# A change to a kernel

A Trainium2 kernel in raw Bass for eight cores. Each change is traced through the code before it is run; then its result is given, and at the end why.

## The inputs

From the reference program:

~~~python
D_MODEL = 1024
BATCH = 1
SEQ = 1024
DEPTH = 1
DN_HEADS = 8
DN_HEAD_DIM = 128
DN_WIDTH = DN_HEADS * DN_HEAD_DIM
DN_CONV = 4
DN_CHUNK = 64
SB_HEADS = 8
SB_HEAD_DIM = 128
SB_WIDTH = SB_HEADS * SB_HEAD_DIM
SB_BLOCK = 128
D_FF = 2816
FFN_CONV = 3
EPS = 1e-6
DN_QKV_END = 3 * DN_WIDTH
DN_A_END = DN_QKV_END + DN_HEADS
DN_B_END = DN_A_END + DN_HEADS
DN_G_END = DN_B_END + DN_WIDTH
SB_QKV_END = DN_G_END + 3 * SB_WIDTH
IN_WIDTH = SB_QKV_END + 2 * D_MODEL
SPLIT_IDX = (DN_QKV_END, DN_A_END, DN_B_END, DN_G_END, SB_QKV_END)
kernel_name = 'hybrid_gdn_stickbreak_convffn'
_drawn_inputs = setup_inputs
def setup_inputs(seed: int = 0) -> dict:
    key = jax.random.key(seed)
    ks = jax.random.split(key, 20)
    L = DEPTH
    nrm = lambda k, shape, fan_in: jax.random.normal(k, shape, jnp.float32) * (fan_in ** -0.5)
    gain = lambda k, shape: 1.0 + 0.02 * jax.random.normal(k, shape, jnp.float32)
    x = jax.random.normal(ks[0], (BATCH, SEQ, D_MODEL), jnp.float32)
    norm1_w = gain(ks[1], (L, D_MODEL))
    w_in = nrm(ks[2], (L, D_MODEL, IN_WIDTH), D_MODEL)
    dn_conv_w = nrm(ks[3], (L, DN_CONV, 3 * DN_WIDTH), DN_CONV)
    dn_A_log = jnp.log(jax.random.uniform(ks[4], (L, DN_HEADS), jnp.float32, 1.0, 16.0))
    dt = jnp.exp(jax.random.uniform(ks[5], (L, DN_HEADS), jnp.float32, np.log(1e-3), np.log(1e-1)))
    dn_dt_bias = dt + jnp.log(-jnp.expm1(-dt))
    dn_norm_w = gain(ks[6], (L, DN_HEAD_DIM))
    w_proj_dn = nrm(ks[7], (L, DN_WIDTH, D_MODEL), DN_WIDTH)
    w_proj_sb = nrm(ks[8], (L, SB_WIDTH, D_MODEL), SB_WIDTH)
    w_out = nrm(ks[9], (L, D_MODEL, D_MODEL), D_MODEL)
    norm2_w = gain(ks[10], (L, D_MODEL))
    ffn_w_up = nrm(ks[11], (L, D_MODEL, 2 * D_FF), D_MODEL)
    ffn_conv_w = nrm(ks[12], (L, FFN_CONV, 2 * D_FF), FFN_CONV)
    ffn_w_down = nrm(ks[13], (L, D_FF, D_MODEL), D_FF)
    norm_f_w = gain(ks[14], (D_MODEL,))
    return {'x': x, 'norm1_w': norm1_w, 'w_in': w_in, 'dn_conv_w': dn_conv_w,
            'dn_A_log': dn_A_log, 'dn_dt_bias': dn_dt_bias, 'dn_norm_w': dn_norm_w,
            'w_proj_dn': w_proj_dn, 'w_proj_sb': w_proj_sb, 'w_out': w_out,
            'norm2_w': norm2_w, 'ffn_w_up': ffn_w_up, 'ffn_conv_w': ffn_conv_w,
            'ffn_w_down': ffn_w_down, 'norm_f_w': norm_f_w}
def setup_inputs(seed=0):
    import zlib
    import numpy as np
    out = dict(_drawn_inputs(seed))
    spreads = {}
    factors = {'norm1_w': 3.724, 'dn_norm_w': 8.0, 'norm2_w': 12.62, 'norm_f_w': 8.264}
    for name, (base, spread) in spreads.items():
        noise = np.random.default_rng([zlib.crc32(name.encode()), seed]).standard_normal(out[name].shape)
        drawn = base * np.exp(spread * noise) if base else spread * noise
        out[name] = __import__('jax').numpy.asarray(drawn.astype(out[name].dtype))
    for name, factor in factors.items():
        out[name] = (out[name] * factor).astype(out[name].dtype)
    return out
~~~

## The kernel

This version passes the check below. Parts that the changes do not touch are left out, as marked.

~~~python
from contextlib import ExitStack
import numpy as np
import concourse.bass as bass
from concourse import mybir
P = 128
CORES = 8
F32 = mybir.dt.float32
F32R = mybir.dt.float32r
BF16 = mybir.dt.bfloat16
ALU = mybir.AluOpType
ACT = mybir.ActivationFunctionType
EPS = 1e-6
BIG = 1e30
HEADS = 8
HALF = 512
LEVELS = 7
FFN_TAPS = 3
DN_TAPS = 4
HALO = FFN_TAPS - 1
OWN = P + HALO
QOWN = OWN + DN_TAPS - 1
# ... lines 22 to 25 left out
CHUNK_SLOT = LEVEL_SLOT + 2 * (LEVELS - 1)
# ... lines 27 to 29 left out
DN_V, DN_K, SB_V, SB_K = range(4)
DN_Q, DN_G, SB_Q = range(3)
BIG_UNITS, OWN_UNITS = 4, 3
OWN_RING = 3
# ... lines 34 to 42 left out
PART_SLOT = [t for t, parts in enumerate(PARTS_IN_SLOT) for _ in range(parts)]
# ... lines 44 to 47 left out
def delta_steps():
    pe = ["k0", "k1", "q", "gk0", "gk1", "gq", "v0", "v1", "kk0", "kk1", "qk", "y0", "y1"]
    act = ["sqk", "lnk", "sqq", "lnq", "rk", "ck", "kd0", "kd1", "eg", "eD", "eT", "vb0", "vb1"]
    dve = ["gk", "gc", "gq", "nb", "D0", "D1", "T", "L0", "L1", "at", "cq", "y0", "y1"]
    pool = [f"C{level}" for level in range(LEVELS)]
    for level in range(1, LEVELS):
        pe += [f"P{level}", f"X{level}", f"Y{level}"]
        act += [f"P{level}", f"K{level}"]
        dve += [f"X{level}", f"Y{level}"]
# ... lines 57 to 65 left out
SCANS = 4
# ... lines 67 to 76 left out
def build(nc, x_t, norm1, w_frame, w_own, w_ab, conv, a_log, dt_bias, dn_norm, w_tail, norm2,
          ffn_conv, norm_f, out):
    KB, T = x_t.shape[1], x_t.shape[2]
    D = KB * P
    TB = T // P
    FB = ffn_conv.shape[1] // 2
    SCALE = float(P) ** -0.5
    OWN_FIRST = T - OWN
    HKEYS = T - P
# ... lines 86 to 90 left out
    DOWN_RING = 3
    DOWN_LAG = 2
    whole = ExitStack()
    with whole:
        def sem(name):
            return whole.enter_context(nc.semaphore(name))
        def sb(name, shape, dt=F32, ctx=whole):
            return ctx.enter_context(nc.sbuf_tensor(name, shape, dt))
        identf, ones = sb("identf", [P, P]), sb("ones", [P, P])
        identb = sb("identb", [P, P], BF16)
        eps, eps_q = sb("eps", [P, 1]), sb("eps_q", [P, 1])
        n1_own = sb("n1_own", [P, KB, QOWN])
        x_own = sb("x_own", [P, KB, OWN])
        rstd_rows = sb("rstd_rows", [P, T])
        o_dn, o_sb = sb("o_dn", [P, HEADS, OWN]), sb("o_sb", [P, HEADS, OWN])
        w_raw = [sb(f"w_raw{i}", [P, KB, P]) for i in (0, 1)]
        w_hi = [sb(f"w_hi{i}", [P, KB, P], F32R) for i in (0, 1)]
        w_lo = [sb(f"w_lo{i}", [P, KB, P], F32R) for i in (0, 1)]
        wo = [sb(f"wo{i}", [P, KB, P]) for i in range(OWN_RING)]
        scratch = sb("scratch", [P, KB, T])
# ... lines 111 to 117 stand in the diff
        sv = sb("sv", [P, TB, P])
        keep, beta = C1, X
        aT = sb("aT", [P, TB, OWN])
        hkeep, hbeta = C0[0:HALO, 0:HKEYS], Y2[0:HALO, 0:HKEYS]
        nq, eg = sb("nq", [P, 2 * P]), sb("eg", [P, 2 * P])
        cq, decT = sb("cq", [P, 2 * P]), sb("decT", [P, 2 * P])
        pre_q, sig_o = sb("pre_q", [P, QOWN]), sb("sig_o", [P, OWN])
        ng = [sb(f"ng{i}", [P, OWN]) for i in (0, 1)]
        nsq = [sb(f"nsq{i}", [P, OWN]) for i in (0, 1)]
        S, rr, vnew = sb("S", [P, P]), sb("rr", [P, P]), sb("vnew", [P, P])
        osq = sb("osq", [P, OWN])
        orow = osq
        sums, logs, rows = sb("sums", [P, 2, TB]), sb("logs", [P, 2, TB]), sb("rows", [P, 3, TB])
        inv = sb("inv", [P, TB])
        G, BETA, NBEG, EGL, EGLAST = range(5)
        tab = sb("tab", [P, HEADS, 5, TB])
        cwt = sb("cwt", [P, HEADS, 3, DN_TAPS])
        dnw = sb("dnw", [P, 1])
        tri, pos_mask, neg_mask = sb("tri", [P, P]), sb("pos_mask", [P, P]), sb("neg_mask", [P, P])
        z_mask = sb("z_mask", [P, P], BF16)
        level_mask = sb("level_mask", [P, LEVELS, P], BF16)
        psum = whole.enter_context(nc.psum_tensor("psum", [P, 8, HALF], F32))
        gemm_bank = [psum[:, 0, :], psum[:, 1, :]]
        z_bank = psum[:, 2:4, :].rearrange("p b n -> p (b n)")
        z_pair = [psum[:, 2, :], psum[:, 3, :]]
# ... lines 143 to 148 stand in the diff
        hi_split, lo_split = sem("hi_split"), sem("lo_split")
        gemm_halves, gemm_read = sem("gemm_halves"), sem("gemm_read")
        own_landed = [sem(f"own_landed{i}") for i in range(OWN_RING)]
        own_done, own_read = sem("own_done"), sem("own_read")
        conv_taps, sigmoids, silus = sem("conv_taps"), sem("sigmoids"), sem("silus")
        delta_products, delta_act = sem("delta_products"), sem("delta_act")
        delta_vec, delta_pool = sem("delta_vec"), sem("delta_pool")
        attn_products, attn_act = sem("attn_products"), sem("attn_act")
        attn_vec, attn_pool = sem("attn_vec"), sem("attn_pool")
        gates_done, x_rstd = sem("gates_done"), sem("x_rstd")
        def chunk(n):
            return slice(n * P, (n + 1) * P)
        def halves(i):
            return slice(i * HALF, (i + 1) * HALF)
        def unit(h, u):
            return BIG_UNITS * h + u
        def own_unit(h, u):
            return OWN_UNITS * h + u
        def head_of(h, u):
            head = h - 1 if u == SB_K else h
            return head if 0 <= head < HEADS else None
# ... lines 170 to 183 left out
        def split_lo(pool, U):
# ... lines 185 to 187 left out
            pool.tensor_tensor(w_lo[U % 2][:, :, :], w_raw[U % 2][:, :, :],
                               w_hi[U % 2][:, :, :].bitcast(F32), ALU.subtract).then_inc(lo_split, 1)
        def splits_at(h, t):
            made = []
            for u in range(BIG_UNITS):
                if head_of(h, u) is None:
                    continue
                U = unit(head_of(h, u), u) + 2
# ... lines 196 to 198 left out
        def own_products(pe, O, width, act_rows, ks=range(8)):
# ... lines 200 to 203 left out
            for k in ks:
                mm = pe.matmul(own_bank(O, width), wo[O % OWN_RING][:, k, :], act_rows[:, k, QOWN - width:QOWN],
                               start=(k == 0), stop=(k == KB - 1))
            if ks[-1] == KB - 1:
                mm.then_inc(own_done, 1)
# ... lines 209 to 215 left out
        def pe_project(pe, h, t, n1_hi, n1_lo, rows_wait=None, between=None):
            for (u, half, k), slot in zip(PARTS, PART_SLOT):
# ... lines 218 to 224 left out
                U = unit(head_of(h, u), u)
# ... lines 226 to 233 left out
                for j, (w, a) in enumerate(((w_hi, n1_hi), (w_hi, n1_lo), (w_lo, n1_hi))):
                    mm = pe.matmul(gemm_bank[half], w[U % 2][:, k, :], a[:, k, halves(half)],
                                   start=(k == 0 and j == 0), stop=(k == KB - 1 and j == 2))
                if k == KB - 1:
                    mm.then_inc(gemm_halves, 1)
                if between is not None:
                    between(u, KB * half + k)
        CONVOLVED = {DN_V: (nv, "v", 2), DN_K: (nk, "k", 1)}
        def act_project(act, h, t):
            for (u, half), done in HALF_DONE.items():
                if u in CONVOLVED and t == done + 5:
                    y, name, _ = CONVOLVED[u]
# ... lines 246 to 249 left out
            for u, done in OWN_DONE.items():
                O = own_unit(h, u)
# ... lines 252 to 265 left out
        def normed(v, dst, products, width, signal):
            v.tensor_tensor(dst, products, rstd_rows[:, T - width:T], ALU.mult).then_inc(signal, 1)
        def vec_project(v, h, t):
            for (u, half), done in HALF_DONE.items():
# ... lines 270 to 272 left out
                U = unit(head, u)
                v.wait_ge(gemm_halves, 2 * U + half + 1)
                if u in CONVOLVED:
                    if half == 0 and (h or u == DN_K):
                        v.wait_ge(conv_taps, step(h, CONVS, "v13") if u == DN_K else step(h - 1, CONVS, "k13"))
                    dst = pre[:, DN_TAPS - 1 + half * HALF:DN_TAPS - 1 + (half + 1) * HALF]
                else:
                    if head:
                        v.wait_ge(attn_products, step(head - 1, A_PE, "v1" if u == SB_V else "hz"))
                    dst = (nsv if u == SB_V else nsk)[:, halves(half)]
                if U == 0:
                    v.wait_ge(x_rstd, half + 1)
                v.tensor_tensor(dst, gemm_bank[half], rstd_rows[:, halves(half)], ALU.mult).then_inc(gemm_read, 1)
            for u, done in OWN_DONE.items():
                O = own_unit(h, u)
# ... lines 288 to 294 left out
                else:
                    if h >= 2:
                        used = (delta_vec, step(h - 2, D_DVE, "no")) if u == DN_G else \
# ... lines 298 to 300 left out
            for (u, half), first in CONV_START.items():
                y, name, row = CONVOLVED[u]
                j = t - first
                if not 0 <= j < DN_TAPS or h == HEADS:
                    continue
                U = unit(h, u)
                if j == 0:
                    v.wait_ge(gemm_read, 2 * U + half + 1)
                    if h and half == 0:
                        v.wait_ge(*((delta_products, step(h - 1, D_PE, "v1")) if u == DN_V else
                                    (delta_act, step(h - 1, D_ACT, "ck"))))
                at = DN_TAPS - 1 - j + half * HALF
                conv_tap(v, y[:, halves(half)], pre[:, at:at + HALF], cwt[:, h, row, :], j,
# ... lines 314 to 320 left out
        def pool_project(pool, h, t):
            for (u, half), first in CONV_START.items():
                y, name, _ = CONVOLVED[u]
                if t == first + 4:
                    pool.wait_ge(sigmoids, step(h, SILUS, f"{name}{half}"))
                    pool.tensor_tensor(y[:, halves(half)], y[:, halves(half)], sig[:, halves(half)],
                                       ALU.mult).then_inc(silus, 1)
            if t == Q_CONV + 4:
                pool.wait_ge(sigmoids, step(h, SILUS, "q"))
                pool.tensor_tensor(nq[:, O0:2 * P], nq[:, O0:2 * P], sig_o[:, :], ALU.mult).then_inc(silus, 1)
            if t == G_SIG:
                pool.wait_ge(sigmoids, step(h, SILUS, "g"))
                pool.tensor_tensor(ng[h % 2][:, :], ng[h % 2][:, :], sig_o[:, :], ALU.mult).then_inc(silus, 1)
        def first(n):
            return slice(n * P // 2, (n + 1) * P // 2)
        def second(n):
            return slice(T // 2 + n * P // 2, T // 2 + (n + 1) * P // 2)
        def to_next(tile, level, r, dst):
            s = 1 << level
            if level == LEVELS - 1:
# ... lines 341 to 346 stand in the diff
            if LEVEL_SLOT <= t < CHUNK_SLOT:
                return 1 + (t - LEVEL_SLOT) // 2, (t - LEVEL_SLOT) % 2
            return None, None
        def chunk_at(t):
            if CHUNK_SLOT <= t < NORM_SLOT:
                return (t - CHUNK_SLOT) // 3, (t - CHUNK_SLOT) % 3
            return None, None
        OWN_COLS = {TB - 2: slice(O0, P), TB - 1: slice(P, 2 * P)}
        def pe_delta(pe, h, t):
            def turn(i, bank, src):
                for q in range(4):
                    tr = pe.transpose(bank[:, chunk(q)], src[:, chunk(4 * i + q)], identf[:, :])
                tr.then_inc(delta_products, 1)
            def as_rows(bank, table, chunks):
                for q, n in enumerate(chunks):
                    tr = pe.transpose(bank[:, chunk(q)], table[:, n:n + 1].to_broadcast([P, P]), identf[:, :])
                tr.then_inc(delta_products, 1)
            if t == 0:
                pe.wait_ge(silus, step(h, SILUS, "k1"))
                if h:
                    pe.wait_ge(attn_vec, step(h - 1, A_DVE, "ht"))
                    pe.wait_ge(attn_act, step(h - 1, A_ACT, "o"))
                for i in (0, 1):
                    turn(i, side_bank[i], nk)
            if t == 1:
                pe.wait_ge(silus, step(h, SILUS, "g"))
                if h:
                    pe.wait_ge(delta_vec, step(h - 1, D_DVE, "no"))
                    pe.wait_ge(delta_act, step(h - 1, D_ACT, "lno"))
                for q in (0, 1):
                    tr = pe.transpose(dbank[0][:, chunk(q)], nq[:, chunk(q)], identf[:, :])
                tr.then_inc(delta_products, 1)
            if t == 3:
                pe.wait_ge(delta_vec, step(h, D_DVE, "gk"))
# ... lines 381 to 383 left out
            if t == 5:
                pe.wait_ge(delta_vec, step(h, D_DVE, "gq"))
                as_rows(dbank[1], rows[:, 0, :], (TB - 2, TB - 1))
            if t == 6:
                for i in (0, 1):
                    pe.wait_ge(delta_act, step(h, D_ACT, f"kd{i}"))
                    turn(i, side_bank[i], nv)
            if t == 7:
                for i in (0, 1):
                    pe.wait_ge(delta_vec, step(h, D_DVE, f"D{i}"))
                    for q in range(4):
                        mm = pe.matmul(z_pair[i][:, chunk(q)], ck[:, chunk(4 * i + q)], ck[:, chunk(4 * i + q)],
                                       start=True, stop=True)
                    mm.then_inc(delta_products, 1)
            if t == 8:
                for n, cols in OWN_COLS.items():
                    mm = pe.matmul(dbank[0][:, 2 * P + cols.start:2 * P + cols.stop], ck[:, chunk(n)], nq[:, cols],
                                   start=True, stop=True)
                mm.then_inc(delta_products, 1)
            if t == 11:
                pe.wait_ge(delta_vec, step(h, D_DVE, "at"))
                pe.wait_ge(delta_act, step(h, D_ACT, "eg"))
                pe.wait_ge(delta_pool, step(h, D_POOL, "C0"))
                for i in (0, 1):
                    turn(i, dbank[i], C0)
            level, part = level_at(t)
            if part == 0:
                pe.wait_ge(delta_vec, step(h, D_DVE, f"Y{level - 1}" if level > 1 else "y1"))
                pe.wait_ge(delta_pool, step(h, D_POOL, f"C{level}"))
                if level > 1:
                    pe.wait_ge(delta_act, step(h, D_ACT, f"K{level - 1}"))
                y = Ys[(level - 1) % 2]
                for n in range(TB):
                    rows_, q = placed(n)
                    mm = pe.matmul(dbank[0][rows_, first(q)], Cs[level % 2][:, first(n)], y[:, second(n)], start=True, stop=True)
                mm.then_inc(delta_products, 1)
                for q in range(TB // 2):
                    tr = pe.transpose(dbank[1][:, chunk(q)], y[:, chunk(q)], identf[:, :])
                tr.then_inc(delta_products, 1)
# ... lines 423 to 430 stand in the diff
                pe.wait_ge(delta_vec, step(h, D_DVE, f"s{n - 1}" if n else "s_init"))
                pe.matmul(dbank[1][:, chunk(0)], ck[:, chunk(n)], S[:, :], start=True,
                          stop=True).then_inc(delta_products, 1)
            if part == 1:
                pe.wait_ge(delta_vec, step(h, D_DVE, f"r{n}"))
                if n == 0:
                    pe.wait_ge(delta_act, step(h, D_ACT, f"K{LEVELS - 1}"))
                pe.matmul(dbank[1][:, chunk(1)], Y[:, chunk(n)], rr[:, :], start=True,
                          stop=True).then_inc(delta_products, 1)
            if part == 2:
                pe.wait_ge(delta_act, step(h, D_ACT, f"vn{n}"))
                if n in OWN_COLS:
                    cols = OWN_COLS[n]
                    pe.matmul(dbank[0][:, cols], S[:, :], cq[:, cols], start=True, stop=False)
                    mm = pe.matmul(dbank[0][:, cols], vnew[:, :], decT[:, cols], start=False, stop=True)
                if n < TB - 1:
                    mm = pe.matmul(dbank[1][:, chunk(2)], kd[:, chunk(n)], vnew[:, :], start=True, stop=True)
                mm.then_inc(delta_products, 1)
            if t == NORM_SLOT + 1:
                pe.wait_ge(delta_act, step(h, D_ACT, "sqo"))
                pe.matmul(dbank[1][:, 0:OWN], ones[:, :], osq[:, :], start=True,
                          stop=True).then_inc(delta_products, 1)
        def act_delta(act, h, t):
            def out(dst, src, func=ACT.Copy, **kw):
                return act.activation(dst, src, func, **kw)
            def col(table, n):
                return tab[:, h, table, n:n + 1]
            if t == 0:
                act.wait_ge(delta_products, step(h, D_PE, "k1"))
                for n in range(TB):
                    last = out(X[:, chunk(n)], side_bank[n // 4][:, chunk(n % 4)], ACT.Square, accum_out=sums[:, 1, n:n + 1])
                last.then_inc(delta_act, 1)
                act.wait_ge(delta_act, step(h, D_ACT, "sqk"))
                out(logs[:, 1, :], sums[:, 1, :], ACT.Ln, bias=eps[:, :]).then_inc(delta_act, 1)
            if t == 1:
                act.wait_ge(delta_products, step(h, D_PE, "q"))
                for n in (0, 1):
                    last = out(eg[:, chunk(n)], dbank[0][:, chunk(n)], ACT.Square, accum_out=sums[:, 0, n:n + 1])
                last.then_inc(delta_act, 1)
                act.wait_ge(delta_act, step(h, D_ACT, "sqq"))
                out(logs[:, 0, 0:2], sums[:, 0, 0:2], ACT.Ln, bias=eps_q[:, :], scale=float(P)).then_inc(delta_act, 1)
                act.wait_ge(delta_act, step(h, D_ACT, "lnk"))
                out(inv[:, :], logs[:, 1, :], ACT.Exp, scale=-0.5).then_inc(delta_act, 1)
            if t == 3:
                out(ck[:, :], nk[:, :]).then_inc(delta_act, 1)
                act.wait_ge(delta_vec, step(h, D_DVE, "nb"))
                for i in (0, 1):
                    for q in range(4):
                        n = 4 * i + q
                        last = out(kd[:, chunk(n)], side_bank[i][:, chunk(q)], scale=col(EGL, n))
                    last.then_inc(delta_act, 1)
            if t == 5:
                act.wait_ge(delta_products, step(h, D_PE, "gq"))
                out(eg[:, O0:2 * P], dbank[1][:, O0:2 * P], ACT.Exp).then_inc(delta_act, 1)
                act.wait_ge(delta_vec, step(h, D_DVE, "D1"))
                out(dec, dec, ACT.Exp, scale=-1.0).then_inc(delta_act, 1)
            if t == 6:
                act.wait_ge(delta_vec, step(h, D_DVE, "T"))
                out(decT[:, O0:2 * P], decT[:, O0:2 * P], ACT.Exp).then_inc(delta_act, 1)
                for i in (0, 1):
                    act.wait_ge(delta_products, step(h, D_PE, f"v{i}"))
                    for q in range(4):
                        n = 4 * i + q
                        last = out(vb[:, chunk(n)], side_bank[i][:, chunk(q)], scale=col(BETA, n))
                    last.then_inc(delta_act, 1)
# ... lines 496 to 506 stand in the diff
            if part == 1:
                act.wait_ge(delta_products, step(h, D_PE, f"vn{n}"))
                out(vnew[:, :], dbank[1][:, chunk(1)]).then_inc(delta_act, 1)
            if t == NORM_SLOT:
                act.wait_ge(delta_products, step(h, D_PE, f"ds{TB - 1}"))
                out(osq[:, :], dbank[0][:, O0:2 * P], ACT.Square).then_inc(delta_act, 1)
            if t == NORM_SLOT + 1:
                act.wait_ge(delta_products, step(h, D_PE, "ss"))
                out(orow[:, :], dbank[1][:, 0:OWN], ACT.Ln, bias=eps[:, :], scale=1.0 / P).then_inc(delta_act, 1)
                act.wait_ge(delta_act, step(h, D_ACT, "lno"))
                out(orow[:, :], orow[:, :], ACT.Exp, scale=-0.5).then_inc(delta_act, 1)
        def vec_delta(v, h, t):
            def col(table, n):
                return tab[:, h, table, n:n + 1]
            def with_norm(row, log, factor, chunks):
                v.scalar_tensor_tensor(out=rows[:, row, chunks], in0=log, scalar=factor,
                                       in1=tab[:, h, G, chunks], op0=ALU.mult, op1=ALU.add).then_inc(delta_vec, 1)
            if t == 1:
                v.wait_ge(delta_act, step(h, D_ACT, "lnk"))
                with_norm(1, logs[:, 1, :], 0.5, slice(0, TB))
                with_norm(2, logs[:, 1, :], -0.5, slice(0, TB))
            if t == 2:
                v.wait_ge(delta_act, step(h, D_ACT, "lnq"))
                with_norm(0, logs[:, 0, 0:2], -0.5, slice(TB - 2, TB))
                v.wait_ge(delta_act, step(h, D_ACT, "rk"))
                v.tensor_tensor(tab[:, h, NBEG:EGL + 1, :], tab[:, h, NBEG:EGL + 1, :],
                                inv[:, :].unsqueeze(1).to_broadcast([P, 2, TB]), ALU.mult).then_inc(delta_vec, 1)
            if t == 3:
                for i in (0, 1):
                    v.wait_ge(delta_products, step(h, D_PE, f"gk{i}"))
                    if i == 0:
                        v.wait_ge(delta_vec, step(h, D_DVE, "gc"))
                    for q in range(4):
                        n = 4 * i + q
                        last = v.scalar_tensor_tensor(out=dec[:, chunk(n)], in0=z_pair[i][:, chunk(q)],
                                                      scalar=rows[:, 2, n:n + 1], in1=pos_mask[:, :],
                                                      op0=ALU.subtract, op1=ALU.max)
                    last.then_inc(delta_vec, 1)
            if t == 5:
                v.wait_ge(delta_act, step(h, D_ACT, "eg"))
                for n, cols in OWN_COLS.items():
                    last = v.scalar_tensor_tensor(out=decT[:, cols], in0=dbank[1][:, cols], scalar=rows[:, 1, n:n + 1],
                                                  in1=neg_mask[:, P - (cols.stop - cols.start):P],
                                                  op0=ALU.subtract, op1=ALU.min)
                last.then_inc(delta_vec, 1)
            if t == 8:
                v.wait_ge(delta_act, step(h, D_ACT, "eD"))
                for i in (0, 1):
                    v.wait_ge(delta_products, step(h, D_PE, f"kk{i}"))
                    for q in range(4):
                        n = 4 * i + q
                        last = v.scalar_tensor_tensor(out=dec[:, chunk(n)], in0=z_pair[i][:, chunk(q)], scalar=col(BETA, n),
                                                      in1=dec[:, chunk(n)], op0=ALU.mult, op1=ALU.mult)
                    last.then_inc(delta_vec, 1)
            if t == 9:
                v.wait_ge(delta_act, step(h, D_ACT, "eT"))
                v.wait_ge(delta_products, step(h, D_PE, "qk"))
                v.tensor_tensor(decT[:, O0:2 * P], dbank[0][:, 2 * P + O0:4 * P], decT[:, O0:2 * P],
                                ALU.mult).then_inc(delta_vec, 1)
                v.tensor_tensor(cq[:, O0:2 * P], nq[:, O0:2 * P], eg[:, O0:2 * P], ALU.mult).then_inc(delta_vec, 1)
            if t == 11:
                for i in (0, 1):
                    v.wait_ge(delta_products, step(h, D_PE, f"y{i}"))
                    v.tensor_tensor(Y.rearrange("p (r n b s) -> p n b r s", r=2, n=TB, s=2)[:, 4 * i:4 * i + 4],
                                    identf[:, :].rearrange("p (b r s) -> p b r s", r=2, s=2).unsqueeze(1)
                                    .to_broadcast([P, TB // 2, P // 4, 2, 2]),
                                    dbank[i].rearrange("p (n b r s) -> p n b r s", n=TB // 2, r=2, s=2),
                                    ALU.subtract).then_inc(delta_vec, 1)
            level, part = level_at(t)
            if part == 0:
                v.wait_ge(delta_products, step(h, D_PE, f"X{level}"))
# ... lines 578 to 586 stand in the diff
                    v.memset(S[:, :], 0.0).then_inc(delta_vec, 1)
                v.wait_ge(delta_products, step(h, D_PE, f"ks{n}"))
                v.scalar_tensor_tensor(out=rr[:, :], in0=dbank[1][:, chunk(0)], scalar=col(NBEG, n),
                                       in1=vb[:, chunk(n)], op0=ALU.mult, op1=ALU.add).then_inc(delta_vec, 1)
            if part == 2 and n < TB - 1:
                v.wait_ge(delta_products, step(h, D_PE, f"ds{n}"))
                v.scalar_tensor_tensor(out=S[:, :], in0=S[:, :], scalar=col(EGLAST, n),
                                       in1=dbank[1][:, chunk(2)], op0=ALU.mult, op1=ALU.add).then_inc(delta_vec, 1)
            if t == NORM_SLOT + 1:
                v.wait_ge(delta_act, step(h, D_ACT, "sqo"))
                v.scalar_tensor_tensor(out=o_dn[:, h, :], in0=dbank[0][:, O0:2 * P], scalar=dnw[:, :],
                                       in1=ng[h % 2][:, :], op0=ALU.mult, op1=ALU.mult).then_inc(delta_vec, 1)
                v.wait_ge(delta_vec, step(h, D_DVE, "no"))
                v.wait_ge(delta_act, step(h, D_ACT, "ero"))
                v.tensor_tensor(o_dn[:, h, :], o_dn[:, h, :], orow[:, :], ALU.mult).then_inc(delta_vec, 1)
        def pool_delta(pool, h, t):
            slot = [8, 8, 11] + [LEVEL_SLOT + 2 * n - 5 for n in range(3, LEVELS)]
            for level in [n for n in range(LEVELS) if slot[n] == t]:
                if level == 0:
                    pool.wait_ge(delta_vec, step(h, D_DVE, "L1"))
                elif level == 2:
                    pool.wait_ge(delta_products, step(h, D_PE, "y1"))
                elif level > 2:
                    pool.wait_ge(delta_products, step(h, D_PE, f"P{level - 2}"))
                if level == 0:
                    pool.tensor_tensor(C0.rearrange("p (n c) -> p n c", n=TB), dec.rearrange("p (n c) -> p n c", n=TB),
                                       level_mask[:, 0, :].unsqueeze(1).to_broadcast([P, TB, P]),
                                       ALU.mult).then_inc(delta_pool, 1)
                else:
                    nb = P >> (level + 1)
                    mask = (level_mask[:, level, :].rearrange("p (b r s) -> p b r s", b=nb, r=2)[:, :, 0, :]
                            .unsqueeze(1).to_broadcast([P, TB, nb, 1 << level]))
                    pool.tensor_tensor(Cs[level % 2][:, 0:T // 2].rearrange("p (n b s) -> p n b s", n=TB, b=nb),
                                       dec.rearrange("p (n b r s) -> p n b r s", n=TB, b=nb, r=2)[:, :, :, 0, :],
# ... lines 621 to 624 left out
        def pe_attn(pe, h, t):
            if t == V_SLOT:
                pe.wait_ge(gemm_read, 2 * unit(h, SB_V) + 2)
                pe.wait_ge(delta_vec, step(h, D_DVE, "L1"))
                for i in (0, 1):
                    for q in range(4):
                        tr = pe.transpose(z_pair[i][:, chunk(q)], nsv[:, chunk(4 * i + q)], identf[:, :])
                    tr.then_inc(attn_products, 1)
            if t == Z_SLOT:
# ... lines 634 to 638 left out
                pe.matmul(z_bank[:, T - P:T], identb[:, :], z_mask[:, :], start=False, stop=True,
                          skip_group_check=True).then_inc(attn_products, 1)
            if t == Z_SLOT + 4:
                pe.wait_ge(attn_act, step(h, A_ACT, "beta0"))
                for i in (0, 1):
                    hi = min(HKEYS, (i + 1) * HALF)
                    pe.matmul(z_bank[0:HALO, i * HALF:hi], nsq[h % 2][:, 0:HALO], nsk[:, i * HALF:hi], start=True, stop=True)
                pe.matmul(z_bank[0:HALO, HKEYS - P:HKEYS], identb[:, O0:P], z_mask[:, :], start=False, stop=True,
                          skip_group_check=True).then_inc(attn_products, 1)
            for r, slot in SHARES_TURN.items():
                if t == slot:
                    pe.wait_ge(attn_pool, step(h, A_POOL, f"a{r}"))
                    for j in range(4 * r, 4 * r + 4):
                        tr = pe.transpose(side_bank[r][:, chunk(j % 4)], beta[:, chunk(j)], identf[:, :])
                    tr.then_inc(attn_products, 1)
            if t == HALO_SLOT + 8:
                pe.wait_ge(attn_pool, step(h, A_POOL, "ha"))
                pe.wait_ge(attn_act, step(h, A_ACT, "t0"))
                for j in range(HB):
                    tr = pe.transpose(t_bank[:, HALO * j:HALO * (j + 1)], hbeta[:, chunk(j)], identf[0:HALO, 0:HALO])
                tr.then_inc(attn_products, 1)
            if t == HALO_SLOT + 10:
                pe.wait_ge(attn_vec, step(h, A_DVE, "ht"))
                for j in range(TB):
                    mm = pe.matmul(ao_bank[:, 0:OWN], sv[:, j, :], aT[:, j, :], start=(j == 0), stop=(j == TB - 1))
                mm.then_inc(attn_products, 1)
# ... lines 665 to 688 left out
        def vec_attn(v, h, t):
            def scan(k, i, names):
                w = k.shape[-1] // SCANS
                first = (SCANS - 1 - i) * w
                stop = first - 1 if first else None
                piece = k[:, first + w - 1:stop:-1]
                if i:
                    v.wait_ge(attn_vec, step(h, A_DVE, f"{names}{i - 1}"))
                v.tensor_tensor_scan(piece, piece, piece, k[:, first + w:first + w + 1] if i else 1.0,
# ... lines 698 to 708 left out
        def pool_attn(pool, h, t):
            def shares(k, b, first, last):
                pool.tensor_tensor(b[:, first:last], b[:, first:last], k[:, first + 1:last + 1], ALU.mult).then_inc(attn_pool, 1)
            for r, done in ((1, SCANS // 2), (0, SCANS)):
                if t == Z_SLOT + done + 1 - r:
                    pool.wait_ge(attn_act, step(h, A_ACT, f"beta{r}"))
                    pool.wait_ge(attn_vec, step(h, A_DVE, f"scan{done - 1}"))
                    shares(keep, beta, r * HALF, min((r + 1) * HALF, T - 1))
# ... lines 717 to 720 left out
        LAST_SLOTS = HALF_DONE[SB_K, 1] + 2
# ... lines 722 to 724 left out
        with frame_ctx:
            n1_hi = sb("n1_hi", [P, KB, T], F32R, frame_ctx)
            n1_lo = sb("n1_lo", [P, KB, T], F32R, frame_ctx)
# ... lines 728 to 730 left out
            AB = 2 * HEADS
# ... lines 732 to 737 left out
            ab = nsk[:, 320:448].rearrange("p (c n) -> p c n", n=TB)
            ab_bank, sum_bank = psum[:, 4, 0:TB * 2 * AB], psum[:, 5, 0:P]
            AB_TURN = HALF_DONE[DN_K, 1] + 2
            SUMS_SLOT = AB_TURN + 6
            ab_sides = ab_bank.rearrange("p (n r c) -> p r c n", n=TB, r=2)
# ... lines 743 to 747 left out
            ab_sum, tab_act, tab_dve, pads = sem("ab_sum"), sem("tab_act"), sem("tab_dve"), sem("pads")
            def squares(k):
                return square_rows[k % 4][:, halves(k // 4)]
            with nc.Block() as block:
                @block.sync
                def _(sp):
# ... lines 754 to 767 left out
                    sp.dma_start(x_own[:, :, :], x_t[:, :, OWN_FIRST:T]).then_inc(x_own_in, 16)
# ... lines 769 to 780 left out
                def _(pool):
# ... lines 782 to 815 left out
                    for level in range(LEVELS):
                        s = 1 << level
                        m = level_mask[:, level, :].rearrange("p (b r) -> p b r", r=2 * s)
# ... lines 819 to 836 left out
                def _(pe):
                    pe.wait_ge(masks, 5)
                    def sum_squares(j):
                        half, pair = j // 4, j % 4
                        pe.wait_ge(x_sum, j + 1)
                        for n in range(4):
                            mm = pe.matmul(dbank[half][:, 2 * n:2 * n + 2], squares(2 * pair + 1)[:, chunk(n)], ones[:, 0:2],
                                           start=(pair == 0 and n == 0), stop=(pair == 3 and n == 3), skip_group_check=True)
                        mm.then_inc(x_ss, 1)
                    def token_factors(half):
                        pe.wait_ge(x_inv, half + 1)
                        for n in range(4):
                            tr = pe.transpose(z_pair[half][:, chunk(n)],
# ... lines 850 to 852 left out
                    def between(u, i):
# ... lines 854 to 867 left out
                        mm = pe.matmul(side_bank[half][0:AB, :], wab_parts[:, k, 0:AB], n1_lo[:, k, halves(half)],
                                       start=False, stop=(k == KB - 1))
                        if k == KB - 1:
                            mm.then_inc(ab_sum, 1)
                    def rows_wait(pe, half, k):
                        pe.wait_ge(n_lo, KB * half + k + 1)
                    for t in range(SLOTS):
                        pe_project(pe, 0, t, n1_hi, n1_lo, rows_wait, between)
                        if t == AB_TURN:
                            pe.wait_ge(ab_read, 2)
                            for n in range(TB):
                                tr = pe.transpose(ab_bank[:, 2 * AB * n:2 * AB * (n + 1)], ab_rows[:, chunk(n)],
# ... lines 880 to 895 left out
                def _(act):
# ... lines 897 to 905 left out
                    def roots(half):
                        act.wait_ge(x_ss, 4 * half + 4)
                        act.activation(std[:, 4 * half:4 * half + 4],
                                       dbank[half][:, 0:8].rearrange("p (n c) -> p n c", c=2)[:, :, 0], ACT.Sqrt,
# ... lines 910 to 939 left out
                        act.activation(tab[:, :, EGL, :], t1, ACT.Exp).then_inc(tab_act, 1)
                        act.activation(tab[:, :, EGLAST, :],
                                       sum_bank[:, 64:128].rearrange("p (h n) -> p h n", h=HEADS),
                                       ACT.Exp).then_inc(tab_act, 1)
                        act.activation(tab[:, :, BETA, :], ab[:, HEADS:, :], ACT.Sigmoid).then_inc(tab_act, 1)
                    for t in range(SLOTS):
                        act_project(act, 0, t)
                        for U in splits_at(0, t):
                            split_hi(act, U)
                        if t == AB_TURN + 1:
                            softplus()
                        if t == SUMS_SLOT + 1:
                            decays()
                    for h in range(HEADS):
                        for t in range(first_slots(h)):
                            act_attn(act, h, t)
                            act_delta(act, h, t)
                            if h < HEADS - 1:
                                act_project(act, h + 1, t)
                            for U in splits_at(h + 1, t):
                                split_hi(act, U)
# ... lines 961 to 967 stand in the diff
                        v.scalar_tensor_tensor(out=n1_lo[:, k, halves(half)], in0=xs[k][:, halves(half)], scalar=n1w[:, k:k + 1],
                                               in1=n1_hi[:, k, halves(half)].bitcast(F32), op0=ALU.mult,
                                               op1=ALU.subtract).then_inc(n_lo, 1)
                    def add_squares(j):
                        k = 2 * (j % 4) + 1
                        v.wait_ge(x_sq_act, j + 1)
                        v.wait_ge(x_sq_pool, j + 1)
                        v.tensor_tensor(squares(k), squares(k), squares(k - 1), ALU.add).then_inc(x_sum, 1)
                    def factors(half):
                        v.wait_ge(x_std, half + 1)
                        v.reciprocal(rstd[:, 4 * half:4 * half + 4], std[:, 4 * half:4 * half + 4]).then_inc(x_inv, 1)
                    split_lo(v, 0)
                    v.wait_ge(c_norm, 16)
                    for i in range(2 * KB):
                        low_part(i // KB, i % KB)
                        if i % 2 and i >= 3:
                            add_squares(i // 2 - 1)
                        if i == KB + 5:
                            factors(0)
                    add_squares(KB - 1)
                    v.wait_ge(tab_act, TAB_ACT["whigh"])
                    v.tensor_tensor(wab_parts[:, :, AB:2 * AB], wab, wab_parts[:, :, 0:AB].bitcast(F32),
                                    ALU.subtract).then_inc(tab_dve, 1)
                    v.memset(pre[:, 0:DN_TAPS - 1], 0.0).then_inc(pads, 1)
                    v.wait_ge(c_small, 16 * 5)
                    def decay_steps():
# ... lines 994 to 998 left out
                        v.tensor_tensor(y_ab, ab[:, 0:HEADS, :], dt_b.unsqueeze(2).to_broadcast([P, HEADS, TB]),
# ... lines 1000 to 1008 left out
                        v.scalar_tensor_tensor(out=gstep.rearrange("p (h n) -> p h n", h=HEADS), in0=y_ab, scalar=-1.0,
                                               in1=ea.unsqueeze(2).to_broadcast([P, HEADS, TB]), op0=ALU.mult,
                                               op1=ALU.mult).then_inc(tab_dve, 1)
                    def decay_sums():
# ... lines 1013 to 1015 left out
                        v.tensor_tensor(t1, sum_bank[:, 64:128].rearrange("p (h n) -> p h n", h=HEADS),
                                        tab[:, :, G, :], ALU.subtract).then_inc(tab_dve, 1)
                    for t in range(SLOTS):
# ... lines 1019 to 1026 left out
                        if t == HALF_DONE[DN_V, 1] + 1:
                            v.tensor_tensor(n1_own[:, :, :], scratch[:, :, T - QOWN:T],
# ... lines 1029 to 1043 left out
        with tail_ctx:
# ... lines 1045 to 1050 left out
            def carve(*shape):
                size = int(np.prod(shape))
                first, place[0] = place[0], place[0] + size
                view = flat[:, first:first + size]
# ... lines 1055 to 1058 left out
            a_ffn = [carve(P) for _ in range(DOWN_RING)]
            upre = [carve(OWN) for _ in range(4)]
            cv = [carve(P) for _ in range(4)]
# ... lines 1062 to 1069 left out
            down_bank = psum[:, 6:8, :].rearrange("p b n -> p (b n)")
# ... lines 1071 to 1087 left out
            def gate_steps(t):
                steps, slots = GATES * KB, MERGE_SLOT - LAST_SLOTS
                first, last = (max(0, min(steps, steps * (u - LAST_SLOTS) // slots)) for u in (t, t + 1))
                blocks_k = [divmod(i, KB) for i in range(first, last)]
# ... lines 1092 to 1101 left out
            def tail_bank(q):
                return psum[:, q % 2, :]
            with nc.Block() as block:
                @block.sync
                def _(sp):
# ... lines 1107 to 1129 left out
                def _(pool):
# ... lines 1131 to 1133 left out
                    for f in range(FB):
# ... lines 1135 to 1137 left out
                        pool.tensor_tensor(d_lo[f % DOWN_RING][:, :, :], landed(pool, down_unit(f)), d_hi[f % DOWN_RING][:, :, :].bitcast(F32),
                                           ALU.subtract).then_inc(down_lo, 1)
                        pool.wait_ge(a_high, f + 1)
                        pool.tensor_tensor(a_lo[f % DOWN_RING][:, :], a_ffn[f % DOWN_RING], a_hi[f % DOWN_RING][:, :].bitcast(F32),
                                           ALU.subtract).then_inc(a_low, 1)
                @block.tensor
                def _(pe):
                    def tail_unit(q, src, ks=range(KB), r=None):
# ... lines 1146 to 1148 left out
                        for k in ks:
                            mm = pe.matmul(tail_bank(q)[:, 0:OWN], w[:, k, :], src[:, k, :], start=(k == 0), stop=(k == KB - 1))
                        if ks[-1] == KB - 1:
                            mm.then_inc(tail_units, 1)
                    def down(f):
                        terms = ((a_hi, d_hi, a_high, down_hi), (a_hi, d_lo, a_high, down_lo), (a_lo, d_hi, a_low, down_hi))
                        for j, (a, w, a_made, w_made) in enumerate(terms):
# ... lines 1156 to 1158 left out
                            for i in (0, 1):
                                mm = pe.matmul(dbank[i], a[f % DOWN_RING][:, :], columns[:, halves(i)], start=(f == 0 and j == 0),
                                               stop=(f == FB - 1 and j == len(terms) - 1))
                        mm.then_inc(down_done, 1)
                    def residual():
                        for m in range(KB):
                            pe.matmul(dbank[m // 4][:, chunk(m % 4)], x_own[:, m, HALO:OWN], identf[:, :], start=False, stop=False)
# ... lines 1166 to 1181 left out
                    pe.wait_ge(delta_vec, step(HEADS - 1, D_DVE, "fo"))
# ... lines 1183 to 1188 left out
                    def sum_squares(i, width, bank):
                        pe.wait_ge(sq_done, i + 1)
                        pe.matmul(bank[:, 0:width], ones[:, :], sq2[i % 2][:, 0:width], start=(i % KB == 0),
                                  stop=(i % KB == KB - 1)).then_inc(sq_summed, 1)
                    for i in range(KB):
                        sum_squares(i, OWN, psum[:, 2, :])
# ... lines 1195 to 1204 left out
                def _(act):
                    def square(i, src, width):
                        if i >= 2:
                            act.wait_ge(sq_summed, i - 1)
                        act.activation(sq2[i % 2][:, 0:width], src, ACT.Square).then_inc(sq_done, 1)
# ... lines 1210 to 1220 left out
                    act.activation(rstd2, psum[:, 2, 0:OWN], ACT.Sqrt, bias=eps[:, :], scale=1.0 / D).then_inc(f_std, 1)
# ... lines 1222 to 1235 left out
                def _(v):
# ... lines 1237 to 1293 left out
                    for i in (0, 1):
                        v.scalar_tensor_tensor(out=x2[:, halves(i)], in0=dbank[i], scalar=rstdf, in1=nfw[:, halves(i)],
                                               op0=ALU.mult, op1=ALU.mult).then_inc(finals, 1)
def kernel(**inputs):
# ... lines 1298 to 1304 left out
    for core in range(CORES):
# ... lines 1306 to 1308 left out
        x_t = np.ascontiguousarray(frame.T.reshape(width // P, P, tokens).transpose(1, 0, 2))
# ... lines 1310 to 1317 left out
    for core in range(CORES):
        y[0, core * P:(core + 1) * P] = np.asarray(results.results[core]["out"])
    return y
def layout(a):
# ... lines 1322 to 1324 left out
    def columns(v):
        return np.ascontiguousarray(v.reshape(-1, P).T)
# ... lines 1327 to 1356 left out
~~~

## The check

Each version is built for the chip and then run in the instruction-level simulator with its race detector on. The run must end, and the outputs must be finite and agree with the reference within bounds. A version can fail by a data race, a semaphore race, a deadlock, NaN or inf, wrong values, a read of memory that it has not written, or a refusal by the build. The simulator fills memory that was never written with NaN and refuses most reads of bytes that still belong to an earlier tile. The race detector takes semaphore waits and drains, with what follows from them, as order. Queue order serves between TensorE's matmuls and transposes, except in the row-tile case below; on another engine it does not order a compute instruction's write after an earlier compute instruction's read, whatever the distance. It also counts as data races, when nothing orders them, two engines on one PSUM bank and 32-partition quadrant, reads included; two matmuls from different row tiles of one tiling mode into one bank and quadrant; and two Pool instructions in which different Q7 cores both read or both write the same 16 partitions, the cores being counted from each operand's start partition. A wait on an engine's compute instruction covers its earlier compute instructions. Most reads of SBUF or PSUM bytes last written under another tensor's name are refused, padding included.

## Change 1, to the kernel above

~~~diff
--- before.py
+++ after.py
@@ -111,7 +111,7 @@
         xs = [scratch[:, i, :] for i in range(KB)]
         X, Y, Y2, C0, C1, dec, vb, kd = xs
         Cs, Ys = [C0, C1], [Y, Y2]
-        R = sb("R", [P, T // 2])
+        R = sb("R", [P, T // 4])
         ck, nk, nv, sig = (sb(n, [P, T]) for n in ("ck", "nk", "nv", "sig"))
         pre = sb("pre", [P, DN_TAPS - 1 + T])
         nsk, nsv = sb("nsk", [P, T]), sb("nsv", [P, T])
@@ -143,6 +143,7 @@
         t_bank, ao_bank = psum[:, 4, :], psum[:, 5, :]
         side_bank = [t_bank, ao_bank]
         dbank = [psum[:, 6, :], psum[:, 7, :]]
+        change = psum[:, 6:8, HALF // 2:HALF]
         def own_bank(O, width):
             return (z_pair if O < OWN_UNITS * HEADS else gemm_bank)[O % 2][:, 0:width]
         raw_landed = [sem(f"raw_landed{i}") for i in (0, 1)]
@@ -341,6 +342,23 @@
                 return tile.rearrange("p (n i) -> p n i", i=s), dst.rearrange("p (n r i) -> p n r i", r=2, i=s)[:, :, r, :]
             return (tile.rearrange("p (g q i) -> p g q i", q=2, i=s),
                     dst.rearrange("p (q g r i) -> p g q r i", q=2, r=2, i=s)[:, :, :, r, :])
+        def change_out(n, level):
+            q, bank = n // 2, change[:, n % 2, :]
+            if level == LEVELS - 1:
+                return bank[:, first(q)]
+            return bank.rearrange("p (d q c i) -> p q c d i", d=2, q=TB // 2, i=1 << level)[:, q]
+        def later_blocks(level, src, dst):
+            s = 1 << level
+            old = src[:, T // 2:T]
+            if level == LEVELS - 1:
+                return [(dst.rearrange("p (q g r i) -> p q g r i", g=2, r=2, i=s)[:, :, :, 1, :],
+                         old.rearrange("p (q g i) -> p q g i", g=2, i=s),
+                         change.rearrange("p g (q i) -> p q g i", i=s))]
+            c = P // (4 * s)
+            there = dst.rearrange("p (d q g c r i) -> p d q g c r i", d=2, g=2, r=2, i=s, c=c)
+            old = old.rearrange("p (q g c d i) -> p q g c d i", g=2, d=2, i=s, c=c)
+            new = change.rearrange("p g (d q c i) -> p q g c d i", d=2, i=s, c=c)
+            return [(there[:, d, :, :, :, 1, :], old[:, :, :, :, d, :], new[:, :, :, :, d, :]) for d in (0, 1)]
         def placed(n):
             return slice(n % 2 * P // 2, (n % 2 + 1) * P // 2), n // 2
         def level_at(t):
@@ -423,8 +441,9 @@
             if part == 1:
                 pe.wait_ge(delta_act, step(h, D_ACT, f"P{level}"))
                 pe.wait_ge(delta_vec, step(h, D_DVE, f"X{level}"))
-                for q in range(TB // 2):
-                    mm = pe.matmul(dbank[1][:, chunk(q)], X[:, chunk(q)], R[:, chunk(q)], start=True, stop=True)
+                for n in range(TB):
+                    rows_, q = placed(n)
+                    mm = pe.matmul(change_out(n, level), X[rows_, chunk(q)], R[rows_, first(q)], start=True, stop=True)
                 mm.then_inc(delta_products, 1)
             n, part = chunk_at(t)
             if part == 0:
@@ -496,11 +515,7 @@
             level, part = level_at(t)
             if part == 0:
                 act.wait_ge(delta_products, step(h, D_PE, f"P{level}"))
-                for g in (0, 1):
-                    rows_ = placed(g)[0]
-                    last = out(R[rows_, :].rearrange("p (q g i) -> p q g i", g=2, i=P // 2)[:, :, g, :],
-                               dbank[0][rows_, 0:T // 4].rearrange("p (q i) -> p q i", i=P // 2))
-                last.then_inc(delta_act, 1)
+                out(R[:, :], dbank[0][:, 0:T // 4]).then_inc(delta_act, 1)
                 kept, there = to_next(Ys[(level - 1) % 2][:, 0:T // 2], level, 0, Ys[level % 2])
                 out(there, kept).then_inc(delta_act, 1)
             n, part = chunk_at(t)
@@ -578,9 +593,9 @@
                 v.tensor_copy(X[:, 0:T // 2], dbank[1]).then_inc(delta_vec, 1)
             if part == 1:
                 v.wait_ge(delta_products, step(h, D_PE, f"Y{level}"))
-                change, there = to_next(dbank[1], level, 1, Ys[level % 2])
-                old, _ = to_next(Ys[(level - 1) % 2][:, T // 2:T], level, 1, Ys[level % 2])
-                v.tensor_tensor(there, old, change, ALU.subtract).then_inc(delta_vec, 1)
+                for there, old, new in later_blocks(level, Ys[(level - 1) % 2], Ys[level % 2]):
+                    last = v.tensor_tensor(there, old, new, ALU.subtract)
+                last.then_inc(delta_vec, 1)
             n, part = chunk_at(t)
             if part == 0:
                 if n == 0:
@@ -961,7 +976,6 @@
                 @block.vector
                 def _(v):
                     v.memset(nq[:, 0:O0], 0.0).then_inc(pads, 1)
-                    v.memset(R[:, :], 0.0).then_inc(pads, 1)
                     v.memset(aT[:, TB - 1, 0:HALO], 0.0).then_inc(pads, 1)
                     def low_part(half, k):
                         v.wait_ge(n_hi, KB * half + k + 1)
~~~

### Trace

1. The hunks, in order:
   - `R` shrinks from [128, 512] to [128, 256] fp32.
   - `change` is a new view of PSUM banks 6 and 7, columns 256..511 of each.
   - `change_out` and `later_blocks` are new address helpers.
   - PE part 1 becomes eight K=64 matmuls in place of four K=128 ones.
   - ACT part 0 becomes one copy into `R`.
   - The DVE `Y{level}` step reads `change`, with two instructions below level 6 and one at level 6.
   - `v.memset(R[:, :], 0.0).then_inc(pads, 1)` goes.

2. Does `R` hold the right blocks? Part 0 of PE writes `dbank[0][rows_, first(q)]` with `rows_, q = placed(n)`.
   - n=0 goes to partitions 0..63, columns 0..63. n=3 goes to partitions 64..127, columns 64..127. n=7 goes to partitions 64..127, columns 192..255.
   - All of [128, 256] is written, and `out(R[:, :], dbank[0][:, 0:T // 4])` copies exactly that.
   - Part 1 reads `R[rows_, first(q)]` at the same coordinates. The former zero blocks are no longer read, so the memset has no printed reader left.

3. Is the product unchanged? `X[:, chunk(q)]` is the transpose of `y[:, chunk(q)]`. Partitions 0..63 carry `first(2q)` and 64..127 carry `first(2q+1)`.
   - The old block-diagonal `R` gave column group g from rows of group g only. The new matmul contracts just `rows_`.
   - For n=3: `X[64:128, 128:256]` against `R[64:128, 64:128]` gives a 128×64 output, the same as the old columns 192..255. The mathematics agrees.

4. Operand legality on PE: both inputs start at partition 0 or 64, K=64, and the output covers 128 partitions from 0. Both starts are legal row positions. Each output is 64 fp32 columns inside one bank. At level 1, s=2, `change_out` views 256 columns as d=2, q=4, c=16, i=2. One n takes [c=16, d=2, i=2], three free dimensions and 64 elements, matching the 64 moving columns. At level 5, c=1. At level 6 it is `bank[:, first(q)]`. Short PSUM runs cost speed by the Trainium skill's PSUM page, but not correctness.

5. Do two row tiles meet in one bank? `change[:, n % 2, :]` selects bank 6 for even n and bank 7 for odd n. `placed(n)` selects rows 0..63 for even n and 64..127 for odd n. So bank 6 sees only the lower row tile and bank 7 only the upper one, at every level. The placement avoids the collision.

6. Accumulation bits: every matmul has `start=True, stop=True`. A later one in bank 6 clears bits of the whole bank but leaves the data of n=0, 2, 4. Nothing accumulates there, so the cleared bits are harmless.

7. Column order at level 1: output column w = 2s·c + s·d + i for chunk n=2q+g.
   - `change_out` places it at bank g, offset 256 + 128d + 32q + s·c + i.
   - `later_blocks` reads `change` as `p g (d q c i)` with c=16 and q=256/(2·16·2)=4, the same place.
   - `old` is 128q + 64g + 4c + 2d + i within `src[:, 512:]`.
   - `there` is 512d + 128q + 64g + 4c + 2r + i with r=1.
   - The old `to_next` sent tile column 2s·G + s·d + i to 512d + 2s·G + s + i. With G = 16(2q+g)+c, 4G = 128q + 64g + 4c. These are identical.

8. Level 3: s=8, c=4; the bank has 2·4·4·8 = 256 and dst 2·4·2·4·2·8 = 1024. Level 5: s=32, c=1, sizes again 256 and 1024. Level 6: `dst` is (q=4, g=2, r=2, i=64), `old` is (4, 2, 64), and `change` is g by (4, 64). n=7 lands at 960..1023 in `dst`, as before. No index leaves its tensor.

9. DVE patterns: the slices have four free dimensions q, g, c, i. `there` and `old` have steps 128, 64, 2s, 1, so q, g and c merge. `new` has steps 32, 512, s, 1, so c and i merge to a run of 32, leaving three dimensions. The existing `y{i}` instruction also passes four free dimensions, with operands that merge differently: Y merges n and b, `identf` merges b, r and s. The three-dimension form therefore fits. Only `new` is in PSUM; the other input and the output are in SBUF.

10. Bank 6 ordering: part 1 now writes it. ACT reads it for `P{level}`, and PE waits `delta_act` for `P{level}` first. PE also waits `delta_vec` for `X{level}`, which closes DVE's read of the whole of bank 7. DVE waits `Y{level}`, set by n=7's matmul. The skill's TensorE page states that matmuls complete in program order, so n=6 in the other bank is covered too.

11. The next writes: part 0 of level+1 waits `delta_vec` `Y{level}`, now on the last of the DVE instructions, which covers both. After level 6, the write for `ks0` waits `s_init`, a DVE memset issued after Y6, whose signal covers Y6. Bank 6 is next written by `ds6`, much later. ACT's next read of bank 6 follows new PE products. The new bank 6 reader is fenced on both sides.

12. SBUF reuse: ACT rewrites `R` at level+1 after `P{level+1}`, which lies behind the eight matmuls on PE. `X` is rewritten after `X{level+1}`. `Ys[level % 2]` was read by PE in the level before, behind `Y{level}`. DVE r=1 blocks and ACT r=0 blocks stay disjoint. In level 1, old Y comes from DVE's `y1`, which PE waited for before the products DVE waits on.

13. Counts: `P`, `K`, `X` and `Y` still give one increment each, so the `step` tables hold. `pads` loses one increment. No printed line waits on `pads`, and any such wait lies in left-out lines. `nq` is consumed after conv, SiLU and `silus`, and `pre` after the self wait on `gemm_read`. On the printed lines nothing needs the lost count.

14. Names: `change` was a local of the DVE branch, and that assignment is removed; the closure view resolves. `first(q)` is the helper already used there. `R` only shrinks, so space eases.

15. No fault emerges from the printed lines. The riskiest new access is the pair of row tiles writing banks 6 and 7. It is closed by `change[:, n % 2, :]` together with `placed(n)`, and by the waits on `P{level}` and `X{level}`. What remains is how the builder treats the split matmul output and any unseen wait on `pads`. The forecast is a pass.

Verdict before the run: it passes the check (chance of passing: 83 in 100).

### Result

The version passed the check. It also gave the right result on a Trainium2 chip.

## Why change 1 passed

A near version failed with a data race:

~~~text
PsumBankConflict: PSUM bank conflict (core 0): PE WRITE(psum) and the earlier PE WRITE(psum) both use PSUM bank 6, partitions 0-31, and nothing orders them: the earlier instruction is PE instruction #385 and engine PE is only synchronized with PE instructions through #371. PSUM collision: two Tensor Engine matmuls from different row tiles (stationary operands at SBUF partitions 0 and 64, tiling mode 64x128) write the same PSUM bank quadrant (partitions 0-127 and 0-127) without ordering. The PE array runs different row tiles of one tiling mode concurrently; on trn2 this is NRT error 1004 (PSUM_COLLISION) at 4 or more fp32 columns per matmul and silently wrong sums at 1-2 columns.
[cut]
~~~

From that version to this one (the hunks that bear on the fault; one other is left out):

~~~diff
--- before.py
+++ after.py
@@ -144,5 +144,5 @@
         side_bank = [t_bank, ao_bank]
         dbank = [psum[:, 6, :], psum[:, 7, :]]
-        changes = psum[:, 6:8, :].rearrange("p b n -> p (b n)")[:, HALF // 2:HALF // 2 + HALF]
+        change = psum[:, 6:8, HALF // 2:HALF]
         def own_bank(O, width):
             return (z_pair if O < OWN_UNITS * HEADS else gemm_bank)[O % 2][:, 0:width]
@@ -343,7 +343,23 @@
             return (tile.rearrange("p (g q i) -> p g q i", q=2, i=s),
                     dst.rearrange("p (q g r i) -> p g q r i", q=2, r=2, i=s)[:, :, :, r, :])
+        def change_out(n, level):
+            q, bank = n // 2, change[:, n % 2, :]
+            if level == LEVELS - 1:
+                return bank[:, first(q)]
+            return bank.rearrange("p (d q c i) -> p q c d i", d=2, q=TB // 2, i=1 << level)[:, q]
+        def later_blocks(level, src, dst):
+            s = 1 << level
+            old = src[:, T // 2:T]
+            if level == LEVELS - 1:
+                return [(dst.rearrange("p (q g r i) -> p q g r i", g=2, r=2, i=s)[:, :, :, 1, :],
+                         old.rearrange("p (q g i) -> p q g i", g=2, i=s),
+                         change.rearrange("p g (q i) -> p q g i", i=s))]
+            c = P // (4 * s)
+            there = dst.rearrange("p (d q g c r i) -> p d q g c r i", d=2, g=2, r=2, i=s, c=c)
+            old = old.rearrange("p (q g c d i) -> p q g c d i", g=2, d=2, i=s, c=c)
+            new = change.rearrange("p g (d q c i) -> p q g c d i", d=2, i=s, c=c)
+            return [(there[:, d, :, :, :, 1, :], old[:, :, :, :, d, :], new[:, :, :, :, d, :]) for d in (0, 1)]
         def placed(n):
             return slice(n % 2 * P // 2, (n % 2 + 1) * P // 2), n // 2
-        CHANGE_ORDER = (0, 5, 2, 7, 1, 4, 3, 6)
         def level_at(t):
             if LEVEL_SLOT <= t < CHUNK_SLOT:
@@ -426,7 +442,7 @@
                 pe.wait_ge(delta_act, step(h, D_ACT, f"P{level}"))
                 pe.wait_ge(delta_vec, step(h, D_DVE, f"X{level}"))
-                for n in CHANGE_ORDER:
+                for n in range(TB):
                     rows_, q = placed(n)
-                    mm = pe.matmul(changes[:, first(n)], X[rows_, chunk(q)], R[rows_, first(q)], start=True, stop=True)
+                    mm = pe.matmul(change_out(n, level), X[rows_, chunk(q)], R[rows_, first(q)], start=True, stop=True)
                 mm.then_inc(delta_products, 1)
             n, part = chunk_at(t)
~~~

Each `Y{level}` matmul now contracts 64 partitions, so even chunks run in the row tile at partition 0 and odd chunks in the one at 64. The most exposed place is the output bank, because nothing waits between the eight matmuls. The message states the deciding rule: matmuls from different row tiles of one tiling mode may not write one bank and quadrant unordered. The Trainium skill's PSUM page agrees.

`change[:, n % 2, :]` picks bank 6 or 7 by the same parity that `placed(n)` uses for the rows. Bank 6 therefore gets only n = 0, 2, 4, 6 and bank 7 only 1, 3, 5, 7, at every level.

The near version wrote `changes[:, first(n)]`, a flat window from column 256 of bank 6 to column 255 of bank 7. That puts n = 0..3 in bank 6 and 4..7 in bank 7. Its `CHANGE_ORDER = (0, 5, 2, 7, 1, 4, 3, 6)` sends 0 and 2, then 1 and 3, to bank 6. Both row tiles meet there with no wait, and the message names bank 6 with stationary operands at partitions 0 and 64. The message does not say which n instruction #385 is.

`later_blocks` then reads the parity layout back into the old block order, so values are kept.

The trace in hindsight. The forecast was right. Step 5 decided it: row-tile parity and bank parity coincide. Steps 7 and 8 carried the values by matching the new address map to the old one. Step 13 is true as written, since it speaks of the printed lines only; it left open whether an unseen line waits for the lost `pads` count, and the pass shows that none depends on it. Step 9 rested on a guess about merged free dimensions; the build accepted the operands. The result also settles the split matmul output that step 15 left open.

To carry over. When a full-height matmul is split into two row tiles with no wait between them, list bank and row tile for every output and check that no bank and quadrant receives both; reordering the issue does not separate them.
